# A change to a kernel

A Trainium2 kernel in Tile for eight cores. Each change is traced through the code before it is run; then its result is given, and at the end why.

## The inputs

From the reference program:

~~~python
D_MODEL = 2048
BATCH = 1
SEQ = 256
DEPTH = 1
GRID_W = 64
CTX_LEN = 256
RWKV_HEADS = 16
RWKV_HEAD_DIM = 64
RWKV_WIDTH = RWKV_HEADS * RWKV_HEAD_DIM
DECAY_LORA = 96
ICL_LORA = 96
GATE_LORA = 64
RWKV_GN_EPS = 64e-5
GLA_HEADS = 4
GLA_KEY_DIM = 128
GLA_VAL_DIM = 256
GLA_QK_WIDTH = GLA_HEADS * GLA_KEY_DIM
GLA_V_WIDTH = GLA_HEADS * GLA_VAL_DIM
GLA_GATE_LORA = 16
GLA_TAU = 16.0
GLA_CHUNK = 64
GLA_NORM_EPS = 1e-5
D_FF_RAW = -(-8 * D_MODEL // 3)
D_FF = -(-D_FF_RAW // 256) * 256
NORM_EPS = 1e-6
RWKV_SPLITS = (RWKV_WIDTH, RWKV_WIDTH, RWKV_WIDTH, DECAY_LORA, DECAY_LORA, ICL_LORA, ICL_LORA, GATE_LORA)
GLA_SPLITS = (GLA_QK_WIDTH, GLA_QK_WIDTH, GLA_V_WIDTH, GLA_V_WIDTH, GLA_GATE_LORA, GLA_GATE_LORA)
RWKV_IN = sum(RWKV_SPLITS)
MIX_IN = RWKV_IN + sum(GLA_SPLITS)
N_IN = MIX_IN + 2 * D_MODEL
kernel_name = 'hybrid_rwkv7_gla_gated_dit_block'
~~~

The reference program's inputs, by name, type and shape, before any split over the cores:

~~~text
x: bfloat16 [1, 256, 2048]
c: bfloat16 [1, 2048]
ctx: bfloat16 [1, 256, 2048]
c_ctx: bfloat16 [2048]
ada_w: bfloat16 [1, 2048, 12288]
ada_b: bfloat16 [1, 12288]
norm_pre_mix: bfloat16 [1, 2048]
norm_post_mix: bfloat16 [1, 2048]
norm_pre_ffn: bfloat16 [1, 2048]
norm_post_ffn: bfloat16 [1, 2048]
w_in: bfloat16 [1, 2048, 10720]
shift_mu: bfloat16 [1, 3520]
rwkv_w0: bfloat16 [1, 2, 1024]
rwkv_w2: bfloat16 [1, 2, 96, 1024]
rwkv_a0: bfloat16 [1, 2, 1024]
rwkv_a2: bfloat16 [1, 2, 96, 1024]
rwkv_g2: bfloat16 [1, 64, 1024]
rwkv_k_k: bfloat16 [1, 1024]
rwkv_k_a: bfloat16 [1, 1024]
rwkv_r_k: bfloat16 [1, 16, 64]
rwkv_ln_g: bfloat16 [1, 1024]
rwkv_ln_b: bfloat16 [1, 1024]
w_rwkv_up: bfloat16 [1, 1024, 2048]
gla_alpha_up: bfloat16 [1, 2, 16, 512]
gla_alpha_b: bfloat16 [1, 2, 512]
gla_norm_g: bfloat16 [1, 1024]
w_gla_up: bfloat16 [1, 1024, 2048]
w_out: bfloat16 [1, 2048, 2048]
ffn_w_gate: bfloat16 [1, 2048, 5632]
ffn_w_up: bfloat16 [1, 2048, 5632]
ffn_w_down: bfloat16 [1, 5632, 2048]
~~~

## The kernel

This version passes the check below. Parts that the changes do not touch are left out, as marked.

~~~python
import ml_dtypes
import numpy as np
import concourse.bass as bass
from concourse import mybir
GROUPS = [list(range(8))]
AF = mybir.ActivationFunctionType
OP = mybir.AluOpType
BF = mybir.dt.bfloat16
F32 = mybir.dt.float32
EXP_HALF = float(np.exp(-0.5))
def input_shard_spec():
    e = ("core_a", "core_b", "hbm")
# ... lines 13 to 23 left out
def _constants():
# ... lines 25 to 39 left out
    ident = np.eye(128, dtype=np.float32)
    headind = np.stack([p < 64, p >= 64], 1).astype(np.float32)
    center = ident - (p[:, None] // 64 == p[None, :] // 64) / 64.0
# ... lines 43 to 50 left out
    parts = dict(ident2=np.concatenate([np.eye(64), np.eye(64)], 0).astype(np.float32), masks=m, headind=headind, headmean=headind / 64.0, center=center, headones=headones,
# ... lines 52 to 56 left out
    return np.concatenate(list(parts.values()), 1).astype(ml_dtypes.bfloat16), off, ident.astype(ml_dtypes.bfloat16), csel[0:16].reshape(16, 512).astype(ml_dtypes.bfloat16)
def kernel(tc, ins, outs):
    nc = tc.nc
    V, S, T, Q = nc.vector, nc.scalar, nc.tensor, nc.gpsimd
    ds = bass.ds
    ins = {k: v[:] for k, v in ins.items()}
# ... lines 63 to 72 left out
    with tc.sbuf_pool(name="wpool", bufs=1) as wp, tc.sbuf_pool(name="tmp", bufs=1) as tp, \
            tc.psum_pool(name="psum", bufs=1) as pp:
        spid = nc.sync.partition_id()
# ... lines 76 to 78 left out
        def sb(shape, dt, name):
# ... lines 80 to 94 left out
            else:
                pool_n[cls] = pool_n.get(cls, 0) + 1
                tag = f"c{cls}_{pool_n[cls]}"
# ... lines 98 to 100 left out
        def free(*tiles):
            for t_ in tiles:
                cls, tag, _ = tile_tag.pop(id(t_))
# ... lines 104 to 108 left out
        def sm(name, dt=F32, n=512):
            return pp.tile([128, n], dt, name=name, tag="sm", bufs=6)
# ... lines 111 to 115 left out
        def gate(ins_, after):
            if after is not None:
                tc.add_manual_dep(ins_.ins, after.ins.name, SYNC, reason="gate")
        load_gate = [None]
        def ld_(out, in_):
            r = nc.sync.dma_start(out=out, in_=in_)
            gate(r, load_gate[0])
            return r
        def mm(out, lhsT, rhs, start=True, stop=True):
            return T.matmul(out, lhsT, rhs, start=start, stop=stop)
        def tt(out, a, b, op, eng=None):
            (eng or V).tensor_tensor(out, a, b, op=op)
        def ts(out, a, s1, s2, o0, o1, eng=None):
            (eng or V).tensor_scalar(out, a, s1, s2, op0=o0, op1=o1)
        def ts1(out, a, s1, o0, eng=None):
            (eng or V).tensor_scalar(out, a, s1, None, op0=o0)
        def stt(out, a, s, b, o0, o1):
            V.scalar_tensor_tensor(out, a, s, b, op0=o0, op1=o1)
        def act(out, a, f, scale=1.0, bias=0.0, **kw):
            S.activation(out, a, f, bias=bias, scale=scale, **kw)
# ... lines 136 to 155 left out
        cst = sb([128, cdata.shape[1]], BF, "cst")
# ... lines 157 to 159 left out
        S.dma_start(out=crow[0:16, :], in_=ins["c"].rearrange("a (k p) -> (a k) p", p=128))
        S.dma_start(out=crow[16:32, :], in_=ins["c_ctx"].rearrange("(k p) -> k p", p=128))
        S.dma_start(out=idt[:], in_=itab[:])
        ident = idt[:]
        def C(name, rows=slice(0, 128)):
            a, b = coff[name]
            return cst[rows, a:b]
        rows = {}
        nrow = {}
        def prm_rows(tile_, name, n, src, eng=None, cols=slice(0, 128)):
# ... lines 170 to 173 left out
            if eng == "sp":
                ld_(tile_[a:a + n, cols], src)
            else:
                (eng or nc.gpsimd).dma_start(out=tile_[a:a + n, cols], in_=src)
        prC = sb([64, 128], BF, "prC")
        V.memset(prC[:], 0.0)
        for r_ in range(6):
            prm_rows(prA, "adab" if r_ == 0 else f"adab{r_}", 2,
                     ins["ada_b"][0, ds(qpid * 256 + r_ * 2048, 256)].rearrange("(t p) -> t p", p=128))
        prm_rows(prA, "npre", 16, ins["norm_pre_mix"].rearrange("a (k p) -> (a k) p", p=128), S)
        for r_ in range(3):
            prm_rows(prB, "mu" if r_ == 0 else f"mu{r_}", 1, ins["shift_mu"][0:1, ds(apid * 128 + r_ * 1024, 128)], S)
        prm_rows(prB, "mul", 1, ins["shift_mu"][0:1, ds(apid * 48 + 3072, 48)], S, cols=slice(0, 48))
        a_ = rows["mul"][1]
        S.dma_start(out=prB[a_:a_ + 1, 64:72], in_=ins["shift_mu"][0:1, ds(apid * 8 + 3456, 8)])
        prm_rows(prB, "w0", 2, ins["rwkv_w0"][0])
        prm_rows(prB, "a0", 2, ins["rwkv_a0"][0])
        prm_rows(prB, "k_k", 1, ins["rwkv_k_k"], S)
        prm_rows(prB, "k_a", 1, ins["rwkv_k_a"], S)
        m1 = sb([128, 8, 4, 2], F32, "m1")
        L = sb([128, 8, 512], BF, "L")
        ex = Exchanges([m1[:], L[:]], 2)
        wA = wt([128, 2, 16, 128], "wA")
        V.memset(wA[:, 0], 0.0)
        ada_v = ins["ada_w"][0].rearrange("(k p) n -> p k n", p=128)
        ada1 = []
        for sec in range(2):
            w = wt([128, 16, 256], f"ada{sec}")
            for hf in range(2):
                ld_(w[:, hf * 8:hf * 8 + 8, :], ada_v[:, hf * 8:hf * 8 + 8, ds(spid * 256 + sec * 2048, 256)])
            ada1.append(w)
        xt = []
        for nm in ("ctx", "x"):
            w = wt([128, 2, 2048], "raw" + nm)
            for t in range(2):
                r = ld_(w[:, t, :], ins[nm][0, t * 128:(t + 1) * 128, :])
# ... lines 210 to 219 left out
        T.transpose(ptp[:, 0:128], crow[:], ident)
# ... lines 221 to 224 left out
        stt(cth[:], cth[:], 1.0, csb[:], OP.add, OP.mult)
        cT = sb([128, 16, 2], BF, "cT")
        ts1(cT[:], cth[:].rearrange("p (c k) -> p k c", c=2), 0.5, OP.mult)
        ptp2 = sm("ptp2", BF, 1024)
        T.transpose(ptp2[:, 0:32], prA[:], ident[0:32, 0:32])
# ... lines 230 to 233 left out
        def pc(name, j=0, n=1):
            tile_, a = rows[name]
            return (prmA if tile_ is prA else prmB if tile_ is prB else prmC)[:, a + j:a + j + n]
        def ada_cols(ws, name, lo, hi, ps=None):
            n = len(ws)
            for k in range(lo, hi):
                for s_, w in enumerate(ws):
                    for t in range(2):
                        o = (s_ * 2 + t) * 2
                        T.matmul(ps[:, o:o + 2], w[:, k, t * 128:(t + 1) * 128], cT[:, k, :],
                                 start=(k == 0 and o == 0), stop=(k == 15 and o == n * 4 - 2))
        ps = sm("adaps1")
        for s_, w in enumerate(ada1):
            for k in range(16):
                for t in range(2):
                    o = (s_ * 2 + t) * 2
                    T.matmul(ps[:, o:o + 2], w[:, k, t * 128:(t + 1) * 128], cT[:, k, :],
                             start=(k == 0 and o == 0), stop=(k == 15 and o == 6))
        mod1 = sb([128, 4, 2], F32, "mod1")
        m1i = V.tensor_tensor(mod1[:], ps[:, 0:8].rearrange("p (a b) -> p a b", b=2), bc(pc("adab", 0, 4), 2), op=OP.add)
        gate(x_last, m1i)
        ex.send(m1[:], mod1[:], repeat="R p a b -> S p R a b")
        s1 = sb([128, 2, 16], F32, "s1")
        b1 = sb([128, 2, 16], F32, "b1")
        win = ins["w_in"][0].rearrange("(k p) n -> p k n", p=128)
        ld_(wA[:, 0, :, 0:48], win[:, :, ds(spid * 48 + 3072, 48)])
        ld_(wA[:, 0, :, 64:72], win[:, :, ds(spid * 8 + 3456, 8)])
        ld_(wA[:, 0, :, 96:100], win[:, :, ds(spid * 4 + 6592, 4)])
        ld_(wA[:, 1], win[:, :, ds(spid * 128 + 1024, 128)])
# ... lines 263 to 265 left out
        for d in range(2):
            ld_(w2t[:, d], ins["rwkv_w2"][0, d].rearrange("(s p) n -> p s n", p=48))
            ld_(a2t[:, d], ins["rwkv_a2"][0, d].rearrange("(s p) n -> p s n", p=48))
        ld_(cst[:], ctab[:])
        wB = wt([128, 2, 16, 128], "wB")
        ld_(wB[:, 0], win[:, :, ds(spid * 128 + 2048, 128)])
        ptp3 = sm("ptp3", BF, 1024)
        T.transpose(ptp3[:, 0:32], prB[:], ident[0:32, 0:32])
# ... lines 274 to 282 left out
        ts1(hmu, pc("mu", 0, 4), 0.5, OP.mult)
        ts(omu, pc("mu", 0, 4), -1.0, 1.0, OP.mult, OP.add)
        hw0 = dcols(2)
        ha0 = dcols(2)
        ts1(hw0, pc("w0", 0, 2), 0.5, OP.mult)
        ts1(ha0, pc("a0", 0, 2), 0.5, OP.mult)
        hka = dcols(1)
        oka = dcols(1)
        ts1(hka, pc("k_a"), 0.5, OP.mult)
        ts(oka, pc("k_a"), -0.5, 1.0, OP.mult, OP.add)
# ... lines 293 to 309 left out
        def sq_act(k, a, b, c):
            act(sqj[:, a:b], xt[k // 2][:, k % 2, a:b], AF.Square, accum_out=ssx[:, k, c:c + 1])
        def sq_dve(k, a, b, c):
            xh = xt[k // 2][:, k % 2, a:b]
            V.scalar_tensor_tensor(sqv[:, 0:b - a], xh, 1.0, xh, op0=OP.mult, op1=OP.mult, accum_out=ssx[:, k, c:c + 1])
# ... lines 315 to 318 left out
        def scale_(k):
            ts1(xt[k // 2][:, k % 2, :], xt[k // 2][:, k % 2, :], rsx[:, k:k + 1], OP.mult)
        hTs = [wt([128, 8, 512], "hTa"), wt([128, 8, 512], "hTb")]
        def hTk(k, a, b):
            return hTs[k // 8][:, k % 8, a:b]
        tps = {}
        def trans(j, kg):
            ps = sm(f"xtp{j}{kg}", BF, 1024)
            for kq in range(4):
                k = 4 * kg + kq
                for t in range(2):
                    T.transpose(ps[:, kq * 256 + t * 128:kq * 256 + (t + 1) * 128], xt[j][:, t, k * 128:(k + 1) * 128], ident)
            tps[j, kg] = ps
        def evac(j, k, eng):
            o, i_ = hTk(k, j * 256, (j + 1) * 256), tps[j, k // 4][:, (k % 4) * 256:(k % 4 + 1) * 256]
            if eng == "V":
# ... lines 335 to 344 left out
        for j, cc_ in enumerate((1, 0)):
            ts1(s1[:, j].rearrange("p (r t) -> p r t", t=2), m1[:, :, 2:4, cc_], 1.0, OP.add)
            tt(s1[:, j], s1[:, j], pc("npre", 0, 16), OP.mult)
# ... lines 348 to 351 left out
        warm = sm("warm")
        for i in range(56):
            mm(warm[:, 0:128], ident, ident)
# ... lines 355 to 370 left out
        for k in range(8):
            T.matmul(lops[:, 0:256], wA[:, 0, k, :], hTk(k, 0, 256), start=(k == 0), stop=False)
# ... lines 373 to 376 left out
        for k in range(8, 16):
            T.matmul(lops[:, 0:256], wA[:, 0, k, :], hTk(k, 0, 256), start=False, stop=(k == 15))
        for kg, eng in ((0, "V"), (1, "S"), (2, "V"), (3, "V")):
            for k in range(4 * kg, 4 * kg + 4):
                evac(1, k, eng)
        for k in range(16):
            T.matmul(lops[:, 256:512], wA[:, 0, k, :], hTk(k, 256, 512), start=(k == 0), stop=(k == 15))
        free(sqj, sqv)
        def proj_k(ps, w, ks, lo=0, n=512):
            for k in ks:
                T.matmul(ps[:, 0:n], w[:, k, :], hTk(k, lo, lo + n), start=(k == 0), stop=(k == 15))
# ... lines 388 to 390 left out
        for sg in range(2):
# ... lines 392 to 394 left out
            ts1(locen[:], pads["lo"][:, sg, 1:257], omu[:, 3:4], OP.mult)
            ts1(losum[:], losum[:], hmu[:, 3:4], OP.mult)
# ... lines 397 to 400 left out
        ex.send(L[:], lo[:], repeat="R p f -> S p R f")
        ex.close()
        free(pads["lo"], locen, losum)
        ld_(wB[:, 1], win[:, :, ds(spid * 128, 128)])
        load_gate[0] = None
        ld_(gl_t[64:72], ins["rwkv_g2"][0].rearrange("(s p) n -> p s n", p=8))
        ld_(gl_t[96:100, 0:4], ins["gla_alpha_up"][0, 0].rearrange("(s p) n -> p s n", p=4))
        ld_(gl_t[96:100, 4:8], ins["gla_alpha_up"][0, 1].rearrange("(s p) n -> p s n", p=4))
        prm_rows(prC, "ln_g", 1, ins["rwkv_ln_g"], "sp")
        prm_rows(prC, "ln_b", 1, ins["rwkv_ln_b"], "sp")
        prm_rows(prC, "r_k", 1, ins["rwkv_r_k"].rearrange("a h p -> a (h p)"), "sp")
        prm_rows(prC, "ab", 2, ins["gla_alpha_b"][0], "sp")
        prm_rows(prC, "ng", 1, ins["gla_norm_g"], "sp")
        prm_rows(prC, "npost", 16, ins["norm_post_mix"].rearrange("a (k p) -> (a k) p", p=128), "sp")
        prm_rows(prC, "npreF", 16, ins["norm_pre_ffn"].rearrange("a (k p) -> (a k) p", p=128), "sp")
        prm_rows(prC, "npostF", 16, ins["norm_post_ffn"].rearrange("a (k p) -> (a k) p", p=128), "sp")
        hsp = nc.sync.snap(spid // 2)
        wC = wt([128, 2, 16, 128], "wC")
        wD = wt([128, 2, 16, 128], "wD")
        ld_(wC[:, 0], win[:, :, ds(hsp * 128 + 4032, 128)])
        ld_(wD[:, 0], win[:, :, ds(hsp * 128 + 3520, 128)])
        ld_(wC[:, 1], win[:, :, ds(spid * 128 + 4544, 128)])
        ld_(wD[:, 1], win[:, :, ds(spid * 128 + 5568, 128)])
        wG = []
        for j in range(2):
            w = wt([128, 16, 256], f"wG{j}")
            ld_(w[:], win[:, :, ds(spid * 256 + 6624 + 2048 * j, 256)])
            wG.append(w)
        ada2 = []
        for sec in range(2, 6):
            w = wt([128, 16, 256], f"ada{sec}")
            ld_(w[:], ada_v[:, :, ds(spid * 256 + sec * 2048, 256)])
            ada2.append(w)
        pmask = sb([128, 8], F32, "pmask")
        ld_(pmask[:], ptab[ds(spid * 128, 128), :])
        csl = sb([16, 512], BF, "csl")
        ld_(csl[:], seltab[:])
        gind = sb([128, 128], F32, "gind")
# ... lines 439 to 446 stand in the diff
        wO = wt([128, 2, 2048], "wO")
        ld_(wO[:], ins["w_out"][0].rearrange("(k p) n -> p k n", p=128))
        HP = (slice(0, 64), slice(64, 128))
        def mask(d, j):
            a = coff["masks"][0] + (d * 8 + j) * 64
            return cst[:, a:a + 64]
        def mask_b(d, j, n):
            return mask(d, j).unsqueeze(1).broadcast_to([128, n, 64])
        def c64(ap):
            return ap.rearrange("p (c t) -> p c t", t=64)
        def permuted(ap):
            return ap.rearrange("p (c r) -> p r c", r=4)
        def nat(ap):
            return ap.rearrange("p (r c) -> p r c", r=4)
        def col_rsqrt(ps_ap, n, name, mul, add, maxv=None):
            c_ = sb([128, n], F32, name + "c")
            if maxv is None:
                ts(c_[:], ps_ap, mul, add, OP.mult, OP.add)
            else:
                ts1(c_[:], ps_ap, maxv, OP.max)
            o = sb([128, n], F32, name + "r")
            tt(o[:], c_[:], mhalf[:, 0:n], OP.pow, Q)
            return o
        def shift_a(ps, name, col, segs):
            S.copy(pads[name][:, :, 1:257], ps[:, 0:segs * 256].rearrange("p (s t) -> p s t", t=256))
        def shift_b(cen, name, col, segs):
            pd = pads[name]
            sm_ = sb([128, segs, 256], BF, name + "sum")
            cen = sb([128, segs, 256], BF, name + "cen")
            tt(sm_[:], pd[:, :, 0:256], pd[:, :, 2:258], OP.add)
            ts1(cen[:], pd[:, :, 1:257], omu[:, col:col + 1], OP.mult)
            ts1(sm_[:], sm_[:], hmu[:, col:col + 1], OP.mult)
            out = sb([128, segs * 256], BF, name + "mix")
# ... lines 480 to 482 left out
        def tok64_mm(src, name):
            ps = sm(name + "ps")
            for c in range(8):
                for h in HP:
                    mm(ps[h, c * 64:(c + 1) * 64], src[h, c * 64:(c + 1) * 64], ident[h, h])
# ... lines 488 to 493 left out
        def blockmm(out, lhs, rhs, chunks, start=True, stop=True, oo=0, ro=0):
            for c in chunks:
                for h in HP:
                    mm(out[h, (c - oo) * 64:(c - oo + 1) * 64], lhs[h, c * 64:(c + 1) * 64],
# ... lines 498 to 505 left out
        T.transpose(ptp4[:, 0:64], prC[:], ident[0:64, 0:64])
        V.tensor_copy(prmC[:], ptp4[:, 0:64])
        ts1(nab, pc("ab", 0, 2), -1.0, OP.mult)
        sqk = sb([128, 512], BF, "sqk")
        act(sqk[:], km[:], AF.Square, scale=pc("k_k"))
        vps = acc("p_v")
        proj_k(vps, wB[:, 0], range(8))
        ps = sm("kss")
        for t in range(4):
            mm(ps[:, 2 * t:2 * t + 2], sqk[:, t * 128:(t + 1) * 128], C("headind"))
# ... lines 516 to 523 left out
        def zw(d):
            ps = sm(f"d{d}zw")
            for s_ in range(2):
                mm(ps[:], w2t[:, d, s_, :], dirs[d]["tw"][:, s_, :], start=(s_ == 0), stop=(s_ == 1))
# ... lines 528 to 531 left out
        def za(d):
            ps = sm(f"d{d}za")
            for s_ in range(2):
                mm(ps[:], a2t[:, d, s_, :], L[0:48, 4 + 2 * d + s_, :], start=(s_ == 0), stop=(s_ == 1))
# ... lines 536 to 597 left out
        def NT_ev(d):
# ... lines 599 to 601 left out
            tt(c64(NT[:]), c64(NT[:]), C("ident2").unsqueeze(1).broadcast_to([128, 8, 64]), OP.add)
# ... lines 603 to 615 left out
        def M_(d):
# ... lines 617 to 619 left out
            for c in X4:
                for h in HP:
                    mm(ps[h, 256 + (c - 4) * 64:256 + (c - 3) * 64], D["be"][h, c * 64:(c + 1) * 64], D["rho"][h, (c - 4) * 64:(c - 3) * 64])
# ... lines 623 to 648 left out
        def lev_T(d, l):
            D = dirs[d]
            W, Tb, TbT = D["W"], D["Tb"], D["TbT"]
            if l < 4:
                ps = sm(f"i{d}{l}T")
# ... lines 654 to 665 left out
        def f_AU(d, hf):
            D = dirs[d]
            if hf == 0:
                D["AU"] = sb([128, 8, 2, 64], BF, f"f{d}AU")
            ps = sm(f"f{d}AU{hf}")
            for c in range(4 * hf, 4 * hf + 4):
                o = (c - 4 * hf) * 128
                for h in HP:
                    mm(ps[h, o:o + 128], D["TbT"][h, c * 64:(c + 1) * 64], D["AZ"][h, c].rearrange("p a b -> p (a b)"))
            (S.copy if hf == 0 else V.tensor_copy)(D["AU"][:, 4 * hf:4 * hf + 4].rearrange("p a b c -> p (a b c)"), ps[:])
        identrow = sb([128, 512], BF, "identrow")
        Q.tensor_copy(c64(identrow[:]), C("ident2").unsqueeze(1).broadcast_to([128, 8, 64]))
        def f_P(d):
            D = dirs[d]
            ps = sm(f"f{d}PT")
            mm(ps[:], ident, identrow[:], True, False)
            for c in A8:
                for h in HP:
                    mm(ps[h, c * 64:(c + 1) * 64], D["AU"][h, c, 0], D["bt"][h, c * 64:(c + 1) * 64], False, c == 7)
# ... lines 685 to 687 left out
        def f_R(d):
            D = dirs[d]
            ps = sm(f"f{d}Rh")
            mm(ps[:, 0:256], ident, D["rho"][:], True, False)
            for c in X4:
                x_ = c - 4
                for h in HP:
                    mm(ps[h, x_ * 64:(x_ + 1) * 64], D["AU"][h, c, 0], D["M"][h, 256 + x_ * 64:256 + (x_ + 1) * 64], False, c == 7)
# ... lines 696 to 700 left out
        def g_z(d):
            ps = sm(f"gz{d}")
            for s_ in range(4):
                mm(ps[:], gl_t[96:100, 4 * d + s_, :], L[96:100, 4 * d + s_, :], start=(s_ == 0), stop=(s_ == 3))
# ... lines 705 to 731 left out
        def g_exp(d):
# ... lines 733 to 736 left out
            exx = sb([128, 256], BF, f"g{d}ex")
# ... lines 738 to 768 left out
        def g_kt(d):
            E_ = gdir[d]
            ps = sm(f"g{d}kt")
            for t in range(4):
                mm(ps[:, t * 128:(t + 1) * 128], E_["kx"][:, t * 128:(t + 1) * 128], ident)
# ... lines 774 to 794 left out
        def g_vt():
            ps = sm("gvt")
            for t in range(4):
                mm(ps[:, t * 128:(t + 1) * 128], G["gvm"][:, t * 128:(t + 1) * 128], ident)
# ... lines 799 to 813 left out
        def g_g(a, b):
# ... lines 815 to 817 left out
            if b == 16:
# ... lines 819 to 821 left out
                stt(permuted(gsil[:]), permuted(gth[:]), 1.0, nat(G["psg"][:, 0:256]), OP.add, OP.mult)
                free(gth)
                G["gsil"] = gsil
        def g_att():
            ps = sm("gatt")
            for d in range(2):
                for c in range(4):
                    o = (d * 2 + c // 2) * 64
                    mm(ps[HP[c % 2], o:o + 64], gdir[d]["kx"][:, 256 + c * 64:256 + (c + 1) * 64], gdir[d]["qx"][:, c * 64:(c + 1) * 64])
# ... lines 831 to 841 left out
        def g_out():
            ps = sm("g2ps")
            for s_ in range(8):
                mm(ps[:, 0:256], gl_t[64:72, s_, :], L[64:72, s_, 256:512], start=(s_ == 0), stop=(s_ == 7))
# ... lines 846 to 849 left out
        def g_S(d, i):
# ... lines 851 to 853 left out
            s_ = sb([128, 128], BF, f"gs{d}_{i}")
            if i == 0:
                for t in range(2):
                    mm(ps[:, 0:128], D["kt"][:, t, :], G["gvt"][:, t, :], t == 0, t == 1)
                ts1(s_[:], ps[:, 0:128], D["f0"][:, cord[0]:cord[0] + 1], OP.mult)
            else:
                c = cord[i - 1]
                mm(ps[:, 0:128], D["kt"][:, 2 + c // 2, :], G["gve"][c % 2][:, c // 2, :], True, False)
                mm(ps[:, 0:128], ident, D[f"s{c}"][:], False, True)
                ts1(s_[:], ps[:, 0:128], D["fac"][:, c:c + 1], OP.mult)
            D[f"s{cord[i]}"] = s_
        def g_o():
            ops = sm("o_gla")
            for pr in range(2):
                o = ops[:, pr * 128:(pr + 1) * 128]
                for d in range(2):
                    mm(o, G["gvt"][:, 2 + pr, :], G["att"][:, d, pr].rearrange("p a b -> p (a b)"), d == 0, False)
                for e in range(2):
                    c = 2 * pr + e
                    for d in range(2):
                        mm(ops[:, c * 64:(c + 1) * 64], gdir[d][f"s{c}"][:], gdir[d]["qx"][:, c * 64:(c + 1) * 64], False, d == 1 and e == 1)
            gsq = sb([128, 256], BF, "gsq")
            act(gsq[:], ops[:, 0:256], AF.Square)
            og = sb([128, 256], F32, "og")
            stt(og[:], ops[:, 0:256], pc("ng"), G["gsil"][:], OP.mult, OP.mult)
            G.update(gsq=gsq, og=og)
        def g_ss():
            ps = sm("gss")
            for t in range(2):
                mm(ps[:, t:t + 1], G["gsq"][:, t * 128:(t + 1) * 128], onesb[:, 0:1])
            gss = sb([128, 2], F32, "gss_s")
            V.tensor_copy(gss[:], ps[:, 0:2])
            exB.send(gsa[:], gss[:], repeat="R p a -> S p R a")
        def g_rs():
            gsm = sb([128, 2, 8], F32, "gsm")
            tt(gsm[:], gsa[:].rearrange("p r a -> p a r"), pmask[:].unsqueeze(1).broadcast_to([128, 2, 8]), OP.mult)
            gst = sb([128, 2], F32, "gst")
            V.reduce_sum(gst[:], gsm[:], axis=mybir.AxisListType.X)
            G["grs"] = col_rsqrt(gst[:], 2, "grs", 1.0 / 256, 1e-5)
        yb_op = [None]
        def g_y():
            grb = sb([128, 2, 128], BF, "grb")
            ts1(grb[:], bc(G["grs"][:], 128), 0.5, OP.mult)
            ps = sm("grbp")
            for t in range(2):
                mm(ps[:, t * 128:(t + 1) * 128], grb[:, t, :], ident)
            yb = sb([128, 256], BF, "yb")
            yb_op[0] = V.tensor_tensor(nat(yb[:]), permuted(G["og"][:]), permuted(ps[:, 0:256]), op=OP.mult)
            exB.send(YB[:], yb[:], repeat="R p f -> S p R f")
        gth2 = [sb([128, 2, 256], BF, f"gate{j}") for j in range(2)]
        gps = {}
        def gate_mm(j, a, b):
            if a == 0:
                gps[j] = acc(f"p_gate{j}")
            for i in range(a, b):
                t, k = i // 16, i % 16
                T.matmul(gps[j][:, t * 256:(t + 1) * 256], wG[j][:, k, t * 128:(t + 1) * 128], hTk(k, 256, 512), start=(k == 0), stop=(k == 15))
            if b == 32:
                act(gth2[j][:], gps[j][:].rearrange("p (t f) -> p t f", t=2), AF.Tanh, scale=0.5)
        m2 = sb([128, 8, 8], F32, "m2")
        gsa = sb([128, 8, 2], F32, "gsa")
        YB = sb([128, 8, 256], BF, "YB")
        YA = sb([128, 8, 256], BF, "YA")
        fill = []
        def F(n=1):
            for _ in range(n):
                if fill:
                    fill.pop(0)()
        tw_(0)
        za(0)
        zw(0)
        tw_(1)
        proj_k(vps, wB[:, 0], range(10, 13))
        rnb = sb([128, 8, 64], BF, "rnb")
        V.tensor_copy(rnb[:], bc(rn[:], 64))
        ps = sm("knb")
        for t in range(4):
            mm(ps[:, t * 128:(t + 1) * 128], rnb[:, 2 * t:2 * t + 2, :].rearrange("p a b -> p (a b)"), ident)
        scan_(0)
        kk = sb([128, 512], BF, "kk")
        stt(kk[:], km[:], pc("k_k"), ps[:], OP.mult, OP.mult)
        free(sqk, rnb)
        zw(1)
        exps(0)
        za(1)
        proj_k(vps, wB[:, 0], range(13, 16))
        scan_(1)
        rps = acc("p_r")
        proj_k(rps, wB[:, 1], range(16), 256, 256)
        be0_(0)
        albe(0)
        NT_mm(0)
        exps(1)
        shift_a(vps, "v", 2, 2)
        fill += [lambda i=i: g_k(i, i + 1) for i in range(16)]
        fill += [lambda i=i: g_q(i, i + 2) for i in range(0, 16, 2)]
        fill += [lambda i=i: g_v(i, i + 1) for i in range(16)]
        fill += [lambda i=i: g_g(i, i + 2) for i in range(0, 16, 2)]
        g_z(0)
        g_z(1)
        NT_ev(0)
        Tb0(0)
        g_sp()
        F(1)
        be0_(1)
        albe(1)
        lev_W(0, 0)
        F(1)
# ... lines 962 to 972 stand in the diff
        lev_W(1, 0)
        g_scan(1)
        g_rb(0)
        g_rb(1)
        F(1)
        ka_(0)
        lev_W(0, 2)
        lev_T(1, 0)
        F(2)
        lev_W(1, 1)
# ... lines 983 to 989 stand in the diff
        F(2)
        tk(0, "al", "at")
        LK_(0)
        lev_W(1, 2)
        vtok = tok64(vm, "vtok")
        F(2)
        kd_(1)
        lev_T(0, 3)
        F(2)
        lev_W(0, 4)
        ka_(1)
        lev_T(1, 2)
        F(1)
        Z_(0)
        lev_W(1, 3)
        F(2)
        rm = shift_b(None, "r", 0, 1)
        tk(1, "al", "at")
        lev_T(0, 4)
        g_kx(0)
        F(1)
        LK_(1)
        rho_(0)
        lev_T(1, 3)
        g_kx(1)
        F(1)
        tk(0, "be", "bt")
        lev_W(1, 4)
        F(1)
        M_(0)
        f_AU(0, 0)
        f_AU(0, 1)
        F(1)
# ... lines 1023 to 1025 left out
        F(1)
# ... lines 1027 to 1029 left out
        F(1)
# ... lines 1031 to 1033 left out
        F(1)
# ... lines 1035 to 1038 left out
        F(2)
        tk(1, "ka", "kt")
        f_R(1)
        F(100)
        g_qx(0)
        g_qx(1)
        fill += [lambda: g_kt(0), lambda: g_kt(1), lambda: g_vt(), lambda: None, lambda: g_out(), lambda: g_S(0, 0), lambda: g_S(1, 0), lambda: g_att(),
                 lambda: g_S(0, 1), lambda: g_S(1, 1), lambda: None, lambda: g_S(0, 2), lambda: g_S(1, 2), lambda: None, lambda: g_S(0, 3), lambda: g_S(1, 3)]
        for D in dirs:
            free(D["AZ"], D["NT"], D["Tb"], D["TbT"], D["be"], D["rho"])
        free(identrow)
        order = [[0, 1, 2, 3, 4, 5, 6, 7], [3, 2, 1, 0, 7, 6, 5, 4]]
        St = [None, None]
        st_ps = [sm("stf"), sm("stb")]
        for i in range(8):
            for d in range(2):
                D = dirs[d]
                c = order[d][i]
                cs = slice(c * 64, (c + 1) * 64)
                D[f"S{i}"] = St[d]
                if i < 7:
                    ps = st_ps[d]
                    for h in HP:
                        mm(ps[h, cs], D["kt"][h, cs], vtok[h, cs], True, False)
                        mm(ps[h, cs], D["bt"][h, cs], D["AU"][h, c, 1], False, i == 0)
                    if i > 0:
                        for h in HP:
                            mm(ps[h, cs], D["PT"][h, cs], St[d][h, :], False, True)
                    nS = sb([128, 64], BF, f"S{d}{i}")
                    ts1(nS[:], ps[:, cs], D["Wc"][:, c:c + 1], OP.mult)
                    St[d] = nS
                F(1)
        gates = [lambda j=j, i=i: gate_mm(j, i, i + 4) for j in range(2) for i in range(0, 32, 4)]
        yps = sm("yps")
        for x_ in range(4):
            c = x_ + 4
            cs = slice(c * 64, (c + 1) * 64)
            xs = slice(x_ * 64, (x_ + 1) * 64)
            for d in range(2):
                D = dirs[d]
                i = order[d].index(c)
                for h in HP:
# ... lines 1081 to 1112 stand in the diff
        yrb = sb([128, 4, 64], BF, "yrb")
        V.tensor_copy(yrb[:], bc(yr[:], 64))
        ps = sm("yrbp")
        for t in range(2):
            mm(ps[:, t * 128:(t + 1) * 128], yrb[:, 2 * t:2 * t + 2, :].rearrange("p a b -> p (a b)"), ident)
        F(2)
        tt(yc[:], yc[:], ps[:, 0:256], OP.mult)
        tt(yc[:], yc[:], bonus[:], OP.add)
        ya = sb([128, 256], BF, "ya")
        tt(ya[:], yc[:], G["out"][:], OP.mult)
        g_rs()
        exB.send(YA[:], ya[:], repeat="R p f -> S p R f")
        F(2)
        g_y()
        F(100)
        mod2 = sb([128, 8], F32, "mod2")
        tt(mod2[:], a2ps[:, 0:16].rearrange("p (a b) -> p a b", b=2)[:, :, 0], pc("adab", 4, 8), OP.add)
        load_gate[0] = yb_op[0]
        exB.send(m2[:], mod2[:], repeat="R p a -> S p R a")
        exB.close()
        for D in gdir:
            free(D["kx"], D["qx"], D["kt"])
        free(ysb, ysq, yc, yrb, bonus, G["out"], ksum, rk, rm, vm, km, kk, vtok)
        free(*[G[n] for n in ("gk", "gq", "gvt", "att", "og", "gsq", "gsil")])
        for D in dirs:
            free(D["M"], D["AU"], D["PT"], D["Rh"], D["bt"], D["kt"], D["kd"])
        gv = ins["ffn_w_gate"][0].rearrange("(k p) n -> p k n", p=128)
        uv = ins["ffn_w_up"][0].rearrange("(k p) n -> p k n", p=128)
        wF = [[None] * 4, [None] * 4]
        def load_F(hf, q):
            w = wt([128, 4, 2, 352], f"wF{hf}{q}")
            ld_(w[:, :, 0, :], gv[:, 4 * q:4 * q + 4, hf * 352:hf * 352 + 352])
            ld_(w[:, :, 1, :], uv[:, 4 * q:4 * q + 4, hf * 352:hf * 352 + 352])
            wF[hf][q] = w
        wN = []
        dv = ins["ffn_w_down"][0]
        KD = [(0, 128), (128, 128), (256, 96), (352, 128), (480, 128), (608, 96)]
        def load_N(j):
            w = wt([128, 2, 2048], f"wN{j}")
            for i in range(2):
                a, n = KD[2 * j + i]
                ld_(w[0:n, i], dv[a:a + n])
            wN.append(w)
        for q in range(4):
            load_F(0, q)
        mT = sb([128, 2, 256], BF, "mT")
        mb = sb([128, 2, 256], F32, "mb")
        ma = sb([128, 2, 256], F32, "ma")
        for j, Y in ((0, YA), (1, YB)):
            ps = acc(f"p_up{j}")
            for t in range(2):
                for k in range(8):
                    T.matmul(ps[:, t * 256:(t + 1) * 256], wU[:, j, k, t * 128:(t + 1) * 128], Y[:, k, :], start=(k == 0), stop=(k == 7))
            pv = ps[:].rearrange("p (a b) -> p a b", b=256)
            if j == 0:
# ... lines 1168 to 1176 stand in the diff
        def k16(ap):
            return ap.rearrange("p (r t) -> p r t", t=2)
        gxc = sb([128, 128], BF, "gxc")
        sh2 = sb([128, 16], F32, "sh2")
        s2 = sb([128, 16], F32, "s2")
        RB = [sb([128, 512], BF, f"RB{j}") for j in range(4)]
        gr = sb([16, 512], BF, "gxr")
        csum = sb([128, 4], F32, "csum")
        xS = sb([128, 512], F32, "xS")
        junk = sb([128, 512], BF, "junk")
        def mod_cols():
            tt(k16(gxc[:, 0:16]), sec2(0), k16(pc("npost", 0, 16)), OP.mult)
            tt(k16(gxc[:, 16:32]), sec2(3), k16(pc("npostF", 0, 16)), OP.mult)
# ... lines 1190 to 1201 stand in the diff
                    mm(ps[:, c * 128:(c + 1) * 128], csl[:, c * 128:(c + 1) * 128], gr[:, 128 * j:128 * j + 128])
                if j in (0, 3):
                    V.tensor_copy(RB[j][:], ps[:])
                else:
# ... lines 1206 to 1211 stand in the diff
            for fg in range(4):
                for t in range(2):
                    ps = acc(f"{name}{fg}{t}") if t == 0 else sm(f"{name}{fg}{t}")
                    for k in range(kt):
                        T.matmul(ps[:], lhs(k, t), rhs(k, fg), start=(k == 0), stop=(k == kt - 1))
                    if t == 0:
                        act(part[:, fg, t], ps[:], AF.Copy, scale=scale)
                    else:
                        ts1(part[:, fg, t], ps[:], scale, OP.mult)
                ex.send(rcv[:, fg], part[:, fg], rearrange="R (S q) t f -> S (R q) t f")
            if mid is not None:
                mid()
            for fg in range(4):
                for t in range(2):
                    zlast[0] = T.matmul(zp[32 * fg:32 * fg + 32, :], C("sel")[:, t * 32:(t + 1) * 32], rcv[:, fg, t],
                                        start=(t == 0), stop=(t == 1))
            free(part, rcv)
            return zp
        rcv = sb([128, 4, 2, 512], BF, "rcv")
# ... lines 1231 to 1240 stand in the diff
        tt(u[:], z[:], RB[0][:], OP.mult)
        act(junk[:], z[:], AF.Square, accum_out=csum[:, 0:1])
        act(junk[:], u[:], AF.Square, accum_out=csum[:, 1:2])
# ... lines 1244 to 1249 stand in the diff
        ts1(sg[:, 3:4], sg[:, 3:4], 1e-6, OP.add)
        tt(uS[:], u[:], RB[2][:], OP.mult)
        t1 = sb([128, 2], F32, "t1")
        ts(t1[:, 0:1], sg[:, 1:2], rz[:], sg[:, 2:3], OP.mult, OP.add)
        ts(t1[:, 1:2], t1[:, 0:1], rz[:], sg[:, 3:4], OP.mult, OP.add)
        ts1(t1[:, 1:2], t1[:, 1:2], 1e-6, OP.max)
        r2 = sb([128, 1], F32, "r2")
        tt(r2[:], t1[:, 1:2], mhalf[:, 0:1], OP.pow, Q)
        yS = sb([128, 512], F32, "yS")
        hn = sb([128, 512], BF, "hn")
        h2 = [sb([128, 8, 32], BF, "h2a"), sb([128, 8, 32], BF, "h2b")]
        hs = [slice(0, 256), slice(256, 512)]
        for hf in range(2):
            stt(yS[:, hs[hf]], uS[:, hs[hf]], rz[:], xS[:, hs[hf]], OP.mult, OP.add)
        for hf in range(2):
            stt(hn[:, hs[hf]], yS[:, hs[hf]], r2[:], RB[3][:, hs[hf]], OP.mult, OP.add)
            ps = sm(f"hnt{hf}", BF, 1024)
            for c in range(2):
                o = hf * 256 + c * 128
                T.transpose(ps[:, c * 128:(c + 1) * 128], hn[:, o:o + 128], ident)
# ... lines 1270 to 1287 stand in the diff
            n = KD[j][1]
            a = (j % 3) * 128
            def ffmm(ps, gu, ks):
                for k in ks:
                    T.matmul(ps[0:n, 0:256], wF[j // 3][k // 4][:, k % 4, gu, a:a + n], rhs2(k), start=(k == korder[0]), stop=(k == korder[-1]))
            ps = anyps(f"ff{j}")
            if j == 0:
                pu = anyps("ff0u")[:, 0:256]
                ffmm(ps, 0, korder[:8])
                ffmm(pu, 1, korder[:8])
                ffmm(ps, 0, korder[8:])
                ffmm(pu, 1, korder[8:])
            else:
                pu = ps[:, 256:512]
                ffmm(ps, 0, korder)
                ffmm(pu, 1, korder)
            fth = sb([128, 256], F32, f"fth{j}")
            act(fth[0:n], ps[0:n, 0:256], AF.Tanh, scale=0.5)
            stt(fth[0:n], fth[0:n], 1.0, ps[0:n, 0:256], OP.add, OP.mult)
            stt(actT[0:n, j, :], fth[0:n], 0.5, pu[0:n], OP.mult, OP.mult)
# ... lines 1308 to 1314 stand in the diff
        u3 = sb([128, 512], F32, "u3")
        act(junk[:], z[:], AF.Square, accum_out=csum[:, 0:1])
        tt(u3[:], z[:], RB[1][:], OP.mult)
        ps = sm("rfsp")
        mm(ps[:, 0:1], gind[:], csum[:, 0:1])
        rf = col_rsqrt(ps[:, 0:1], 1, "rf", 1.0 / 2048, 1e-6)
        xo = [sb([128, 256], BF, "xoa"), sb([128, 256], BF, "xob")]
        for hf in range(2):
# ... lines 1323 to 1332 stand in the diff
~~~

## The check

Each version is built for the chip and then run in the instruction-level simulator with its race detector on. The run must end, and the outputs must be finite and agree with the reference within bounds. A version can fail by a data race, a semaphore race, a deadlock, NaN or inf, wrong values, a read of memory that it has not written, or a refusal by the build. The simulator fills memory that was never written with NaN and refuses most reads of bytes that still belong to an earlier tile. Tile gives a tile its slot at its first write; tiles of one tag take their slots in the order in which the code first writes them, while other ready work may be reordered; a deadlock over slots is found when the kernel is built.

## Change 1, to the kernel above

~~~diff
--- before.py
+++ after.py
@@ -439,8 +439,7 @@
         ld_(gind[:], gtab[:])
         xres = sb([128, 512], BF, "xres")
         for g in range(4):
-            for t in range(2):
-                ld_(xres[32 * g + 16 * t:32 * g + 16 * t + 16, :], ins["x"][0, ds(spid * 16 + t * 128, 16), g * 512:(g + 1) * 512])
+            ld_(xres[32 * g:32 * g + 32, :], ins["x"][0, ds(spid * 32, 32), g * 512:(g + 1) * 512])
         wU = wt([128, 2, 8, 256], "wU")
         ld_(wU[:, 1], ins["w_gla_up"][0].rearrange("(k p) n -> p k n", p=128))
         ld_(wU[:, 0], ins["w_rwkv_up"][0].rearrange("(k p) n -> p k n", p=128))
@@ -962,11 +961,11 @@
         NT_mm(1)
         lev_T(0, 0)
         NT_ev(1)
-        F(3)
+        F(4)
         Tb0(1)
         g_scan(0)
         lev_W(0, 1)
-        F(2)
+        F(3)
         shift_a(rps, "r", 0, 1)
         kd_(0)
         lev_T(0, 1)
@@ -983,7 +982,7 @@
         lev_T(0, 2)
         g_exp(0)
         g_exp(1)
-        F(6)
+        F(9)
         vm = shift_b(None, "v", 2, 2)
         lev_W(0, 3)
         lev_T(1, 1)
@@ -1081,32 +1080,33 @@
                     mm(yps[h, xs], vtok[h, cs], D["M"][h, xs], d == 0, False)
                     mm(yps[h, xs], D["AU"][h, c, 1], D["M"][h, 256 + x_ * 64:256 + (x_ + 1) * 64], False, False)
                     mm(yps[h, xs], D[f"S{i}"][h, :], D["Rh"][h, xs], False, d == 1)
-        g_o()
-        fill += gates
         a2ps = sm("adaps2")
-        fill += [lambda i=i: ada_cols(ada2, "2", i, i + 4, a2ps) for i in range(0, 16, 4)]
+        ada = [lambda i=i: ada_cols(ada2, "2", i, i + 2, a2ps) for i in range(0, 16, 2)]
+        fill += gates[:8]
+        for i in range(8):
+            fill += [gates[8 + i], ada[i]]
         ysb = sb([128, 256], BF, "ysb")
         V.tensor_copy(ysb[:], yps[:, 0:256])
         ksum = sb([128, 256], BF, "ksum2")
         tt(ksum[:], dirs[0]["kd"][:, 256:512], dirs[1]["kd"][:, 256:512], OP.add)
         F(1)
-        ps = sm("ycp")
-        mm(ps[:, 0:256], C("center"), ysb[:])
-        g_ss()
+        psc = sm("ycp")
+        mm(psc[:, 0:256], C("center"), ysb[:])
         ysq = sb([128, 256], BF, "ysq")
-        act(ysq[:], ps[:, 0:256], AF.Square)
+        act(ysq[:], psc[:, 0:256], AF.Square)
         rk = sb([128, 256], BF, "rk")
         stt(rk[:], rm[:], pc("r_k"), ksum[:], OP.mult, OP.mult)
+        g_o()
         ps2 = sm("bon")
         ps3 = sm("yvar")
-        F(1)
         for t in range(2):
             mm(ps3[:, 2 * t:2 * t + 2], ysq[:, t * 128:(t + 1) * 128], C("headmean"))
         yr = col_rsqrt(ps3[:, 0:4], 4, "yr", 1.0, 64e-5)
         mm(ps2[:, 0:256], C("headones"), rk[:])
+        g_ss()
         F(2)
         yc = sb([128, 256], F32, "yc")
-        ts1(yc[:], ps[:, 0:256], pc("ln_g"), OP.mult)
+        ts1(yc[:], psc[:, 0:256], pc("ln_g"), OP.mult)
         bonus = sb([128, 256], BF, "bonus")
         tt(bonus[:], ps2[:, 0:256], vm[:, 256:512], OP.mult)
         ts1(bonus[:], bonus[:], pc("ln_b"), OP.add)
@@ -1168,9 +1168,8 @@
                 stt(mb[:], gth2[j][:], 1.0, pv, OP.add, OP.mult)
             else:
                 for t in range(2):
-                    tk_ = slice(t * 128, t * 128 + 128)
-                    stt(ma[:, :, tk_], gth2[j][:, :, tk_], 1.0, pv[:, :, tk_], OP.add, OP.mult)
-                    tt(mT[:, :, tk_], ma[:, :, tk_], mb[:, :, tk_], OP.add)
+                    stt(ma[:, t], gth2[j][:, t], 1.0, pv[:, t], OP.add, OP.mult)
+                    tt(mT[:, t], ma[:, t], mb[:, t], OP.add)
         free(ma, mb, YA, YB, *gth2)
         def sec2(j):
             return m2[:, :, 2 * j:2 * j + 2]
@@ -1190,12 +1189,12 @@
             ts1(k16(s2[:]), sec2(2), 1.0, OP.add)
             tt(gxc[:, 32:48], s2[:], pc("npreF", 0, 16), OP.mult)
             V.tensor_copy(k16(gxc[:, 48:64]), sec2(1))
+        def mod_rows():
+            act(junk[:], xres[:], AF.Square, accum_out=csum[:, 3:4])
             ptg = sm("gxt", BF, 1024)
             for j in range(4):
                 T.transpose(ptg[0:16, 128 * j:128 * j + 128], gxc[:, 16 * j:16 * j + 16], ident)
             V.tensor_copy(gr[:], ptg[0:16, 0:512])
-        def mod_rows():
-            act(junk[:], xres[:], AF.Square, accum_out=csum[:, 3:4])
             for j in (0, 2, 3, 1):
                 ps = sm(f"gxb{j}")
                 for c in range(4):
@@ -1206,6 +1205,12 @@
                     S.copy(RB[j][:], ps[:])
             tt(xS[:], xres[:], RB[2][:], OP.mult)
         zlast = [None]
+        def tblk(ap, t):
+            return ap.rearrange("p (s t q) -> p t s q", t=2, q=16)[:, t]
+        def warm_(n):
+            w_ = sm("warm")
+            for _ in range(n):
+                mm(w_[:], ident, cst[:, 0:512])
         def token_reduce(name, kt, lhs, rhs, scale, ex, rcv, mid=None):
             part = sb([128, 4, 2, 512], BF, "part")
             zp = sm(name + "z")
@@ -1231,10 +1236,11 @@
         H2 = [sb([128, 8, 8, 32], BF, "H2a"), sb([128, 8, 8, 32], BF, "H2b")]
         mod_cols()
         ex = Exchanges([rcv[:], H2[0][:], H2[1][:]], 6)
-        z = token_reduce("wo", 2, lambda k, t: mT[:, k, t * 128:(t + 1) * 128], lambda k, g: wO[:, k, g * 512:(g + 1) * 512], 0.5, ex, rcv, mod_rows)
+        z = token_reduce("wo", 2, lambda k, t: tblk(mT[:, k], t), lambda k, g: wO[:, k, g * 512:(g + 1) * 512], 0.5, ex, rcv, mod_rows)
         load_gate[0] = zlast[0]
-        for q in range(3):
+        for q in range(2):
             load_F(1, q)
+        warm_(5)
         u = sb([128, 512], F32, "u")
         uS = sb([128, 512], F32, "uS")
         jv = sb([128, 512], BF, "jv")
@@ -1244,6 +1250,7 @@
         V.scalar_tensor_tensor(jv[:], u[:], 2.0, xres[:], op0=OP.mult, op1=OP.mult, accum_out=csum[:, 2:3])
         ps = sm("rzsp")
         mm(ps[:, 0:4], gind[:], csum[:])
+        warm_(10)
         rz = col_rsqrt(ps[:, 0:1], 1, "rz", 1.0 / 2048, 1e-6)
         sg = sb([128, 4], F32, "sg")
         ts1(sg[:], ps[:, 0:4], 1.0 / 2048, OP.mult)
@@ -1270,18 +1277,20 @@
             load_gate[0] = S.copy(h2[hf][:].rearrange("p (g c) i -> p g c i", c=2), ps[:, 0:256].rearrange("p (c g i) -> p g c i", c=2, g=4))
             ex.send(H2[hf][:], h2[hf][:], repeat="R p k i -> S p R k i")
         ex.close()
+        warm_(10)
         x2 = sb([128, 512], F32, "x2")
         stt(x2[:], u[:], rz[:], xres[:], OP.mult, OP.add)
         rcv2 = sb([128, 4, 2, 512], BF, "rcv2")
         XO = [sb([128, 8, 256], BF, "XOa"), sb([128, 8, 256], BF, "XOb")]
         ex = Exchanges([rcv2[:], XO[0][:], XO[1][:]], 6)
         free(u, uS, xS, yS, hn, jv)
+        load_F(1, 2)
         load_F(1, 3)
         for j in range(3):
             load_N(j)
         load_gate[0] = None
         def rhs2(k):
-            return H2[k % 4 // 2][:, :, (k // 4) * 2 + k % 2, :].rearrange("p r (t q) -> p t r q", t=2)
+            return H2[k % 4 // 2][:, :, (k // 4) * 2 + k % 2, :]
         korder = [k for k in range(16) if k % 4 < 2] + [k for k in range(16) if k % 4 >= 2]
         actT = sb([128, 6, 256], BF, "actT")
         for j in range(6):
@@ -1308,7 +1317,7 @@
             free(fth)
         free(*H2)
         def dl(k, t):
-            return actT[0:KD[k][1], k, t * 128:(t + 1) * 128]
+            return tblk(actT[0:KD[k][1], k], t)
         def dr(k, g):
             return wN[k // 2][0:KD[k][1], k % 2, g * 512:(g + 1) * 512]
         z = token_reduce("dn", 6, dl, dr, 1.0, ex, rcv2)
@@ -1323,10 +1332,9 @@
             stt(xo[hf][:], u3[:, hs[hf]], rf[:], x2[:, hs[hf]], OP.mult, OP.add)
             ex.send(XO[hf][:], xo[hf][:], repeat="R p f -> S p R f")
         ex.close()
-        ov = outs[0][0].rearrange("(t r q) (g h f) -> h g t q r f", t=2, r=8, g=4, h=2)
+        ov = outs[0][0].rearrange("(r i) (g h f) -> h g i r f", r=8, g=4, h=2)
         for hf in range(2):
             for g in range(4):
-                for t in range(2):
-                    eng = nc.sync if t == 0 else nc.scalar
-                    eng.dma_start(out=ov[hf, g, t], in_=XO[hf][32 * g + 16 * t:32 * g + 16 * t + 16])
+                eng = nc.sync if g % 2 == 0 else nc.scalar
+                eng.dma_start(out=ov[hf, g], in_=XO[hf][32 * g:32 * g + 32])
         ms.__exit__(None, None, None)
~~~

### Trace

1. Hunks in order.
   a. `xres` load: eight 16-row DMAs become four 32-row DMAs from `ds(spid * 32, 32)`.
   b. `F` counts: 3→4, 2→3, 6→9. This touches where the `fill` items are popped, and the PSUM tag acc.
   c. `g_o` and `g_ss` move later, `gates` and `ada` interleave, `ps` becomes `psc`, and one `F(1)` goes.
   d. The `ma`/`mT` loop splits on dim 1 instead of token halves.
   e. The transposes into `ptg` move from `mod_cols` to `mod_rows`.
   f. New `tblk` and `warm_`; the `lhs` of both token reduces goes through `tblk`.
   g. `load_F(1, 2)` moves after the `h2` sends, and three `warm_` calls are added.
   h. `rhs2` loses its rearrange.
   i. `ov` and the final DMAs change to 32-row blocks.

2. Which token sits on row 32g+i of `xres`? Core s now loads tokens 32s+i; the last core reads 224 to 255, inside SEQ. Rows 32g to 32g+31 for g=0..3 cover all 128 partitions, so all are written before `mod_rows` reads them.

3. Does the first reduce deliver the same tokens? `ap.rearrange("p (s t q) -> p t s q", t=2, q=16)[:, t]` has s=8, so stationary column 16s+q is token 32s+16t+q. `part[:, fg, t]` therefore has that token on partition 16s+q. The send `"R (S q) t f -> S (R q) t f"` sends partition 16S+q to core S.
   Samples: S=0,t=0,q=0 is token 0; S=3,t=1,q=5 is 96+16+5=117; S=7,t=1,q=15 is 255.
   `C("sel")[:, t * 32:(t + 1) * 32]` is defined in left-out lines. Old `xres` rows 16t+q held token 128t+16S+q, and the old reduce sent that token with the same t and q, so `sel` maps (R q), t to row 16t+q. The row now is token 32S+16t+q = 32S+i. It agrees with step 2.

4. Is `tblk(...)` legal as the stationary operand? It has partition dim 0, then [32,8] and [1,16], 128 columns in all, bf16 in SBUF. The Trainium skill's SBUF page says an operand is one start address with step/num pairs in a 4-D layout, and later dims are steps along the partition. The largest reach is 7*32+16+15=255 inside a 256-column row. For `dl`, partitions are `0:KD[k][1]`, matching `dr`. Whether the builder accepts an unflattened `lhsT` is not printed; elsewhere 3-D `lhsT` is flattened, though `rhs2` already passed an unflattened multi-dim moving operand. A small residual risk of refusal remains.

5. FFN side. `hn` row 32g+i transposes to column c*128+32g+i; `h2` becomes (g c), i; the send lands in `H2[hf][:, R, k, i]`. New `rhs2` yields [128, 8, 32], column 32r+i, which is token 32r+i. So `actT` is in natural token order, and `dl` uses the same `tblk` as step 3. The k index is unchanged. Shape 8*32=256 matches `ps[0:n, 0:256]`.

6. Output. `"(r i) (g h f) -> h g i r f"` with r=8, g=4, h=2 gives i=32, f=256. `ov[hf, g]` is [32, 8, 256], as is `XO[hf][32 * g:32 * g + 32]`. Partition 32g+i, slot r holds token 32r+i, features 512g+256h+f. Four g values and two halves cover every element once, on disjoint bytes, so sync and scalar queues need no mutual order.
   The row index i=t*16+q still runs 0..31 for one token across groups, so the use of `gind` over equal i is unaffected.

7. `F` counts. `fill` has 16 g_k, 8 g_q, 16 g_v, 8 g_g. Could g_q open an acc tile before `shift_a(rps, ...)`? Before that line the pops are 1+1+4+3=9, all g_k. Then 1 and 2 make 12, and `F(9)` makes 21. Item 17, the first g_q, comes after `shift_a(rps` in code order, so `rps` has its reader already. Item 16 falls in the same call as before (old total 16).
   Item 24 now falls at cumulative 25 after `vtok`, formerly after `lev_W(1, 3)`. Item 40 stays in `F(100)` (39 pops before it by the printed calls). `g_kx` still follows item 16. An earlier g_q may allocate its SBUF tile sooner; the sizes are left out, growth is at most a small bf16 tile.

8. Is `fill` empty when `gates` go in? The list before has 16 entries and the state loop calls `F(1)` 8*2=16 times. Yes, so all `g_S` ran and `g_att`, `g_vt` exist before the moved `g_o`.

9. New fill: gate 0 chunks 0..7, then gate 1 chunk i followed by `ada[i]`. Pops: 1, then 2, 2, 2, then `F(100)`. By `g_y` seven gate-0 chunks are out; chunk 7 evacuates `gps[0]` by `act` before chunk 8 opens `gps[1]`. `a2ps` is first written in `F(100)`, after `grbp`.
   `ada[0]` covers k=0,1 and `ada[7]` k=14,15; start fires only at k=0,o=0 and stop at k=15,o=14, with n=4. The PSUM page says the one `first_mm` clears the bank's bits and later columns overwrite, so the single start is right; interleaved gates lie in another tile and bank. `mod2` reads after `F(100)`.

10. sm slots around the move: `psc` (held until `yc`), `ops`, `ps3`, `ps2`, then `gss`: five at most, each with its reader emitted, under 6. Does anything read the old `ps` name? `ysq` and `yc` both use `psc`; the next reader of `ps` follows `ps = sm("yrbp")`. `g_ss` needs `G["gsq"]`, written in `g_o` above it. Exchange order stays gsa, YA, YB, m2. `yr` is written before `yrb`.

11. `ma[:, t]`, `gth2[j][:, t]`, `pv[:, t]`, `mb[:, t]` are all [128, 256]; t=0,1 cover both halves. `stt` takes one PSUM tensor, `pv`, so the PSUM page's one-PSUM-input limit holds.

12. `ptg` move: `gxc` columns 0..63 are written in `mod_cols`, called before the reduce; `mod_rows` transposes them, copies `gr`, then uses `gr` in `mm`. `zp` is first written after `mid()`, so it takes a slot behind `ptg` and the `gxb` tiles, all with readers.

13. `warm_`: `ident` and `cst[:, 0:512]` are bf16; `coff["masks"]` alone spans 16*64=1024 columns, so 512 exist. `ld_(cst[:], ctab[:])` filled them, and `cst` remains in use by `C("sel")`. Output is 512 fp32, one bank. Repeated writes come from TensorE alone, in order per the PSUM page. Does an unread tile keep its slot? Its last accessor is the last `mm`, after which it releases; the early `warm` tile has the same shape of use. The tile name "warm" repeats; the slot follows the tag "sm".

14. `load_F`: order of first writes stays F(1,0), F(1,1), F(1,2), F(1,3), N. F(1,2) is now gated on the `S.copy` for `h2[1]`, which needs only the wo reduce and norms, not `wF[1]`; F(1,2) is first read in the FFN for j=3. No cycle appears.

15. Weighing: the token relabelling agrees at load, both reduces, the gather and the store. Slot order closes by counts. The riskiest new access is the strided `lhsT` from `tblk`; step 4's 4-D operand layout and the 255 reach close it as far as printed. A pass is forecast, with small remaining risk from builder refusal or left-out allocation.

Verdict before the run: it passes the check (chance of passing: 88 in 100).

### Result

The version was refused by the build.

~~~text
AssertionError: matmul: the stationary operand (lhsT) lowers to [[512, 128], [32, 8], [1, 16]], which must be a [K, M] pattern with exactly one free dimension (got 3 dims including the partition dim); slice or rearrange lhsT so its free dims merge (the compiler back end: "RHS AP can only have one free dimension")
~~~

## Why change 1 failed

Another version passed the same check. Against the failing version:

~~~diff
--- before.py
+++ after.py
@@ -906,7 +906,7 @@
                 gps[j] = acc(f"p_gate{j}")
             for i in range(a, b):
                 t, k = i // 16, i % 16
-                T.matmul(gps[j][:, t * 256:(t + 1) * 256], wG[j][:, k, t * 128:(t + 1) * 128], hTk(k, 256, 512), start=(k == 0), stop=(k == 15))
+                T.matmul(gps[j][:, t * 256:(t + 1) * 256], wG[j][:, k, t * 128:(t + 1) * 128], hTk(k, 256, 512).rearrange("p (s t q) -> p t s q", t=2, q=16), start=(k == 0), stop=(k == 15))
             if b == 32:
                 act(gth2[j][:], gps[j][:].rearrange("p (t f) -> p t f", t=2), AF.Tanh, scale=0.5)
         m2 = sb([128, 8, 8], F32, "m2")
@@ -1162,7 +1162,7 @@
             ps = acc(f"p_up{j}")
             for t in range(2):
                 for k in range(8):
-                    T.matmul(ps[:, t * 256:(t + 1) * 256], wU[:, j, k, t * 128:(t + 1) * 128], Y[:, k, :], start=(k == 0), stop=(k == 7))
+                    T.matmul(ps[:, t * 256:(t + 1) * 256], wU[:, j, k, t * 128:(t + 1) * 128], Y[:, k, :].rearrange("p (s t q) -> p t s q", t=2, q=16), start=(k == 0), stop=(k == 7))
             pv = ps[:].rearrange("p (a b) -> p a b", b=256)
             if j == 0:
                 stt(mb[:], gth2[j][:], 1.0, pv, OP.add, OP.mult)
@@ -1206,7 +1206,7 @@
             tt(xS[:], xres[:], RB[2][:], OP.mult)
         zlast = [None]
         def tblk(ap, t):
-            return ap.rearrange("p (s t q) -> p t s q", t=2, q=16)[:, t]
+            return ap[:, t * 128:(t + 1) * 128]
         def warm_(n):
             w_ = sm("warm")
             for _ in range(n):
@@ -1290,7 +1290,7 @@
             load_N(j)
         load_gate[0] = None
         def rhs2(k):
-            return H2[k % 4 // 2][:, :, (k // 4) * 2 + k % 2, :]
+            return H2[k % 4 // 2][:, :, (k // 4) * 2 + k % 2, :].rearrange("p r (t q) -> p t r q", t=2)
         korder = [k for k in range(16) if k % 4 < 2] + [k for k in range(16) if k % 4 >= 2]
         actT = sb([128, 6, 256], BF, "actT")
         for j in range(6):
~~~

The message names a matmul whose stationary operand lowers to `[[512, 128], [32, 8], [1, 16]]`. That is `tblk(mT[:, k], t)`. `mT` is `[128, 2, 256]`, so its row holds 512 elements. `ap.rearrange("p (s t q) -> p t s q", t=2, q=16)[:, t]` leaves s with step 32 and count 8, and q with step 1 and count 16. The two merge only if the outer step equals 16. It is 32, because the other t's 16 tokens lie between, so two free dimensions remain and the builder refuses. The rule, one free dimension for `lhsT`, comes from the message. The first `token_reduce` ("wo") meets it; `dl` passes `actT` (row 6*256 = 1536) through the same `tblk` and would likely be refused too (not run).

The repair cures this. `tblk` becomes `ap[:, t * 128:(t + 1) * 128]`, one free dimension. The permutation moves to moving operands: `hTk(k, 256, 512)` and `Y[:, k, :]` in the gate and up matmuls, and `H2` in `rhs2`. Their outputs then already stand in (t s q) order, so column 128t+16s+q is token 32s+16t+q, which the loads and stores of the change expect. All four edits belong together: with the `tblk` edit alone the columns would be the wrong tokens.

On a chip. The build refuses this version, so no program exists and nothing reaches a chip.

The trace in hindsight. Step 4 reached the deciding operand and wrote out its pattern, "then [32,8] and [1,16], 128 columns in all". It then tested it against the general 4-D operand layout and left "a small residual risk of refusal". The support it took, that `rhs2` "already passed an unflattened multi-dim moving operand", concerns the other operand of the matmul and says nothing about the stationary one. The step noticed that elsewhere 3-D `lhsT` is flattened, as in `rnb[:, 2 * t:2 * t + 2, :].rearrange("p a b -> p (a b)")`, but did not ask whether `tblk`'s dims could merge likewise: 8 steps of 32 over runs of 16 cannot. Every other printed `lhsT` is a single run or merges to one.

Step 15 repeated the error by letting the 4-D layout "close" the access. The token arithmetic of steps 2, 3, 5 and 6 stands. Step 3's inference of `sel`, whose definition is left out, follows from the old loads and the old reduce of a version that passed, and the repair, which keeps `sel` and the new `xres` rows, passed too.

To carry over. When a change puts a rearranged slice into a matmul's `lhsT`, write its [step, count] pairs and check that the free dims merge into one; a multi-dim pattern accepted as the moving operand is no evidence for the stationary one.
